# A change to a kernel

A Trainium2 kernel in Tile. Each change is traced through the code before it is run; then its result is given, and at the end why.

## The inputs

From the reference program:

~~~python
D_MODEL = 2048
BATCH = 1
SEQ = 256
DEPTH = 2
N_A_LAYERS = DEPTH // 2
N_B_LAYERS = DEPTH - N_A_LAYERS
EPS = 1e-6
GLA_HEADS = 4
GLA_KEY_DIM = D_MODEL // 2
GLA_VAL_DIM = D_MODEL
GLA_HEAD_K = GLA_KEY_DIM // GLA_HEADS
GLA_HEAD_V = GLA_VAL_DIM // GLA_HEADS
GLA_GATE_RANK = 16
GLA_GATE_NORMALIZER = 16.0
GLA_CHUNK = 64
MOBA_HEADS = 16
MOBA_HEAD_DIM = D_MODEL // MOBA_HEADS
MOBA_BLOCK = 256
MOBA_TOPK = 3
MOBA_Q_CHUNK = 32
REL_BUCKETS = 32
REL_MAX_DISTANCE = 128
FFN_HIDDEN = ((8 * D_MODEL // 3 + 255) // 256) * 256
CONV_WIDTH = 3
kernel_name = "yoco_gla_moba_convffn_t5bias"
_drawn_inputs = setup_inputs
def setup_inputs(seed: int = 0) -> dict:
    key = jax.random.key(seed)
    ks = jax.random.split(key, 21)
    f32 = jnp.float32
    def nrm(k, shape, scale):
        return jax.random.normal(k, shape, f32) * scale
    def gain(k, shape):
        return 1.0 + 0.02 * jax.random.normal(k, shape, f32)
    D, KD, VD, R = D_MODEL, GLA_KEY_DIM, GLA_VAL_DIM, GLA_GATE_RANK
    HD = MOBA_HEADS * MOBA_HEAD_DIM
    F = FFN_HIDDEN
    return {
        "x": nrm(ks[0], (BATCH, SEQ, D), 1.0),
        "gla_norm": gain(ks[1], (N_A_LAYERS, D)),
        "gla_w_in": nrm(ks[2], (N_A_LAYERS, D, 2 * KD + 2 * VD), D ** -0.5),
        "gla_gk_w1": nrm(ks[3], (N_A_LAYERS, D, R), D ** -0.5),
        "gla_gk_w2": nrm(ks[4], (N_A_LAYERS, R, KD), R ** -0.5),
        "gla_gk_b": nrm(ks[5], (N_A_LAYERS, KD), 0.1),
        "gla_o_norm": gain(ks[6], (N_A_LAYERS, GLA_HEAD_V)),
        "gla_w_out": nrm(ks[7], (N_A_LAYERS, VD, D), VD ** -0.5),
        "kv_norm": gain(ks[8], (D,)),
        "kv_w": nrm(ks[9], (D, 2 * HD), D ** -0.5),
        "k_norm_w": gain(ks[10], (MOBA_HEAD_DIM,)),
        "moba_norm": gain(ks[11], (N_B_LAYERS, D)),
        "moba_w_q": nrm(ks[12], (N_B_LAYERS, D, HD), D ** -0.5),
        "moba_q_norm": gain(ks[13], (N_B_LAYERS, MOBA_HEAD_DIM)),
        "moba_w_out": nrm(ks[14], (N_B_LAYERS, HD, D), HD ** -0.5),
        "rel_bias": nrm(ks[15], (REL_BUCKETS, MOBA_HEADS), 0.2),
        "ffn_norm": gain(ks[16], (DEPTH, D)),
        "ffn_w_up": nrm(ks[17], (DEPTH, D, 2 * F), D ** -0.5),
        "ffn_conv_w": nrm(ks[18], (DEPTH, CONV_WIDTH, 2 * F), CONV_WIDTH ** -0.5),
        "ffn_conv_b": nrm(ks[19], (DEPTH, 2 * F), 0.02),
        "ffn_w_down": nrm(ks[20], (DEPTH, F, D), F ** -0.5),
    }
def setup_inputs(seed=0):
    import zlib
    import numpy as np
    out = dict(_drawn_inputs(seed))
    spreads = {}
    factors = {'gla_o_norm': 4.389,
     'kv_norm': 8.0,
     'k_norm_w': 8.0,
     'moba_norm': 8.0,
     'moba_q_norm': 8.0,
     'ffn_norm': 3.051,
     'ffn_conv_b': 3.02,
     'rel_bias': 3.101}
    for name, (base, spread) in spreads.items():
        noise = np.random.default_rng([zlib.crc32(name.encode()), seed]).standard_normal(out[name].shape)
        drawn = base * np.exp(spread * noise) if base else spread * noise
        out[name] = __import__('jax').numpy.asarray(drawn.astype(out[name].dtype))
    for name, factor in factors.items():
        out[name] = (out[name] * factor).astype(out[name].dtype)
    return out
~~~

## The kernel

This version passes the check below. Parts that the changes do not touch are left out, as marked.

~~~python
import math
from contextlib import ExitStack, nullcontext
import concourse.bass as bass
import concourse.tile as tile
from concourse import mybir
from concourse._compat import with_exitstack
F32 = mybir.dt.float32
F32R = mybir.dt.float32r
I32 = mybir.dt.int32
AF = mybir.ActivationFunctionType
OP = mybir.AluOpType
AX = mybir.AxisListType
PSUM = bass.MemoryType.PSUM
DRAM = bass.MemoryType.DRAM
D = 2048
S = 256
KT = D // 128
NP = KT // 2
KD = 1024
VD = 2048
GH = 4
HV = VD // GH
MH = 16
F = 5632
FT = F // 128
EPS = 1e-6
NEG = -3.0e38
C_GN, C_KVN, C_MN, C_FN, C_ON, C_KN, C_QN, C_CW = 0, 16, 32, 48, 80, 84, 85, 86
C_CB = C_CW + 2 * 3 * 2 * FT
NC_COLS = C_CB + 2 * 2 * FT
def _order(text):
    return [(int(k.rstrip("+^")), k[len(k.rstrip("+^")):]) for k in text.split()]
LAG = 8
UP_LAG = (8, 11)
EARLY = (1, 3)
ASIDE = (5, 7, 9, 11, 13, 15, 16)
MADE = {5: 0, 17: (1, 4), 7: 1, 9: 2, 11: 3, 19: (4, 4), 13: 5, 15: 6, 16: 7, 12: 9, 14: 11, 10: 8, 8: 10, 18: 6, 6: 4}
FIRST = "0 1+ 2 3+ 4 5+ 7+ 6 9+ 11+ 8 13+ 15+ 10 16+ 17+ 18 19+ 12+ 14+ 20 21"
ORDERS = [[_order(FIRST), _order("0 2 4 6 1+ 3+ 5+ 7+ 9+ 11+ 13+ 18 15^ 14+ 16+ 17^ 19+ 12^ 10+ 8^ 20 21")],
          [_order(FIRST), _order("0 1+ 3+ 5+ 2 7+ 9+ 11+ 4 13^ 15+ 16+ 17^ 6+ 18^ 19+ 12^ 14+ 10^ 8+ 20 21")]]
def _tail(order):
    return min(3, len(order) - 1 - max(i for i, (_, seven) in enumerate(order) if seven))
class WeightStream:
    AHEAD = 2
    def __init__(self, tc, raw, parts):
        self.tc, self.nc, self.raw, self.parts = tc, tc.nc, raw, parts
        self.halves = []
        self.tiles, self.split = {}, {}
        self.n_dma = self.n_split = 0
        self.cuts, self.lead = {}, {}
        self.loads, self.holds, self.row = [], {}, None
        self.slot, self.first, self.x_low = None, None, None
    def _half(self, src, deep, far, home=""):
        self.halves.append((src, deep, far, home))
    @staticmethod
    def rows(w, g, c0, n=2048):
        return w[g, 128 * c0:128 * (c0 + n)].rearrange("(p c) -> p c", p=128)
    def add(self, w, g, cols, deep):
        for c0 in range(0, cols, 2048):
            n = min(2048, cols - c0)
            rows = self.rows(w, g, c0, n)
            for o in range(0, n, 1024):
                self._half(rows[:, o:o + 1024], deep, 7)
    def add_quads(self, w, g, order, parked):
        for i, (_, seven) in enumerate(order):
            rows = self.rows(w, g, 2048 * i)
            if seven:
                self._half(rows[:, 512:1024], True, 10)
                self._half(rows[:, 1024:2048], True, 10)
                for o in (0, 1024):
                    self._half(parked[g, i][:, o:o + 1024], True, 10, seven)
            else:
                for o in (0, 1024):
                    self._half(rows[:, o:o + 1024], True, 10)
    def buffer(self, name="wraw"):
        return self.raw.tile([128, 1024], F32, name=name, tag="half")
    def start(self, engine, dst, src):
        n = len(self.loads)
        with self.tc.issue_after(self.row) if self.row and n < 32 else nullcontext():
            d = engine.dma_start(dst, src)
        self.loads.append(d.ins)
        if engine is self.nc.sync:
            self.row = d.ins
        if n in self.holds:
            self.behind(d, self.holds[n])
        return d
    def behind(self, d, n):
        self.tc.add_manual_dep(d.ins, self.loads[n].name,
                               mybir.DependencyInfo(mybir.DependencyClass.Sync, mybir.DependencyReason.DATA))
    def _dma(self, upto):
        while self.n_dma < min(upto, len(self.halves)):
            n = self.n_dma
            src, _, _, home = self.halves[n]
            width = src.shape[1]
            t = self.slot([128, 1024], F32, "sums") if home == "^" else self.buffer("ahead" if home else "wraw")
            for a, b in self.cuts.get(n, ((0, width),)):
                self.load = self.start(self.nc.sync, t[:, a:b], src[:, a:b])
                for job in self.lead.get((n, a), ()):
                    job()
            self.tiles[n] = t[:, :width]
            self.n_dma += 1
    def prefetch(self, i):
        nc = self.nc
        while self.n_split < len(self.halves):
            n = self.n_split
            _, deep, far, _ = self.halves[n]
            if n > i + self.AHEAD + deep:
                break
            self._dma(n + 1)
            src = self.tiles.pop(n)
            hi = self.parts.tile([128, 1024], F32R, name="whi")
            lo = self.parts.tile([128, 1024], F32R, name="wlo")
            for a, b in ((0, 512), (512, 1024)) if n < 4 else ((0, src.shape[1]),):
                with self.tc.issue_after(self.first) if n + a else nullcontext():
                    self.high = nc.scalar.copy(hi[:, a:b], src[:, a:b])
                with nullcontext() if n + a else self.tc.issue_after(self.x_low):
                    self.low = nc.vector.tensor_sub(lo[:, a:b], src[:, a:b], hi[:, a:b].bitcast(F32))
            self.split[n] = (hi, lo)
            self.n_split += 1
            self._dma(n + 1 + far)
    def get(self, i, less=0):
        self.prefetch(i - less)
        return self.split.pop(i)
@with_exitstack
def trunk(ctx: ExitStack, tc: tile.TileContext, xT, cst, msk, w1p, w2a, w_k, w_qa, w_v2, w_v, w_gt, w_got2, w_got,
          w_up02, w_up0, w_dn0, w_kk, w_kv, w_mq2, w_mq, w_mot, w_up12, w_up1, w_dn1, rel, onehot, out):
    nc = tc.nc
    V, A, T = nc.vector, nc.scalar, nc.tensor
    keep = ctx.enter_context(tc.tile_pool(name="keep", bufs=1))
    big = ctx.enter_context(tc.tile_pool(name="big", bufs=32))
    raw = ctx.enter_context(tc.tile_pool(name="raw", bufs=10))
    parts = ctx.enter_context(tc.tile_pool(name="parts", bufs=4))
    tmp = ctx.enter_context(tc.tile_pool(name="tmp", bufs=6))
    small = ctx.enter_context(tc.tile_pool(name="small", bufs=2))
    acc_ps = ctx.enter_context(tc.tile_pool(name="acc_ps", bufs=3, space=PSUM))
    mis_ps = ctx.enter_context(tc.tile_pool(name="mis_ps", bufs=2, space=PSUM))
    dram = ctx.enter_context(tc.tile_pool(name="dram", bufs=1, space=DRAM))
    def slot(shape, dt, name):
        return big.tile(shape, dt, name=name, tag="slot")
    def temp(name, shape=(128, 2, S), dt=F32):
        return tmp.tile(list(shape), dt, name=name, tag="temp")
    def bank(name, shape):
        return mis_ps.tile(list(shape), F32, name=name, tag="bank")
    ws = WeightStream(tc, raw, parts)
    ahead = [[(g, i) for g, order in enumerate(orders) for i, (_, seven) in enumerate(order) if seven]
             for orders in ORDERS]
    parked = []
    for layer, todo in enumerate(ahead):
        t = dram.tile([len(todo), 128, 2048], F32, name=f"tsum{layer}")
        parked.append({at: t[n] for n, at in enumerate(todo)})
    plan = [(w_v2, 1, 16384), (w_k, 2, 8192), (w_qa, 2, 8192), (w_v, 2, 8192), (w_gt, 4, 8192), (w_got2, 1, 16384), (w_got, 2, 8192),
            (w_up02, 1, 16384), (w_up0, FT // 2 - 2, 8192), (w_dn0, 2, None),
            (w_mq2, 1, 16384), (w_mq, 2, 8192), (w_kk, 4, 8192), (w_kv, 4, 8192), (w_mot, 4, 8192),
            (w_up12, 1, 16384), (w_up1, FT // 2 - 2, 8192), (w_dn1, 2, None)]
    for w, groups, cols in plan:
        for g in range(groups):
            if cols:
                ws.add(w, g, cols, False)
            else:
                layer = int(w is w_dn1)
                ws.add_quads(w, g, ORDERS[layer][g], parked[layer])
    ws.slot = slot
    hs = [slot([128, 2, 2, S], F32, f"h{p}") for p in range(NP // 2)]
    h = [hs[p // 2][:, p % 2] for p in range(NP)]
    cs = keep.tile([128, NC_COLS], F32, name="cs")
    mk = keep.tile([128, 256], F32, name="mk")
    ones = keep.tile([128, 128], F32R, name="ones")
    one = keep.tile([128, 1], F32, name="one")
    kqw = keep.tile([128, 1], F32, name="kqw")
    mhalf = keep.tile([128, 8], F32, name="mhalf")
    V.memset(ones.bitcast(F32), 1.0)
    idle = slot([128, 512], F32R, "idle")
    nc.gpsimd.memset(idle.bitcast(F32), 0.0)
    junk = bank("junk", (128, 512))
    for _ in range(10):
        T.matmul(junk, ones, idle, start=True, stop=True)
    V.memset(one, 1.0)
    gn = keep.tile([128, KT], F32, name="gn")
    V.memset(mhalf, -0.5)
    def load_x(p):
        for i in range(2) if p == 0 else (slice(0, 2),):
            ws.start(nc.sync if p else A, h[p][:, i], xT[p].rearrange("a (b c) -> a b c", b=2)[:, i])
# ... lines 183 to 188 left out
    def load_rest():
        ws.holds.update((len(ws.loads) + i, 12) for i in range(4))
        ws.start(nc.sync, w1f.rearrange("a b c -> a (b c)"), w1p)
        ws.start(nc.sync, w2s, w2a)
        ws.start(nc.sync, cs, cst)
        ws.start(nc.sync, mk, msk)
# ... lines 195 to 200 left out
    def col(c):
        return gn[:, c - C_GN:c - C_GN + 1] if C_GN <= c < C_GN + KT else cs[:, c:c + 1]
    def make_xw(p, c, name):
        x = slot([128, 2, 2 * S], F32R, name)
        for i in range(2):
            n = col(c + 2 * p + i)
            if ws.x_low:
                hi = A.activation(x[:, i, :S], h[p][:, i, :], AF.Copy, scale=n)
                ws.first = ws.first or hi.ins
            else:
                V.tensor_scalar(x[:, i, :S], h[p][:, i, :], n, None, op0=OP.mult)
            low = V.scalar_tensor_tensor(x[:, i, S:], h[p][:, i, :], n, x[:, i, :S].bitcast(F32),
                                         op0=OP.mult, op1=OP.subtract)
            ws.x_low = ws.x_low or low.ins
        return x
    def add_squares(p, acc):
        if p == 0:
            A.activation(acc, h[p], AF.Square)
        else:
            sq = temp("hsq")
            A.activation(sq, h[p], AF.Square)
            V.tensor_add(acc, acc, sq)
    def rsqrt(dst, src, scale, shape):
        m = temp("rs_m", shape)
        V.tensor_scalar(m, src, scale, EPS, op0=OP.mult, op1=OP.add)
        y = temp("rs_y", shape)
        A.activation(y, m, AF.Ln)
        A.activation(y, y, AF.Exp, scale=-0.5)
        u = temp("rs_u", shape)
        A.activation(u, y, AF.Square)
        V.tensor_mul(u, u, m)
        V.tensor_scalar(u, u, -0.5, 1.5, op0=OP.mult, op1=OP.add)
        V.tensor_mul(dst, y, u)
    def spread_sum(ps, sq):
        halves_ = temp("sum_parts", dt=F32R)
        split(halves_[:, 0], halves_[:, 1], sq)
        for i in range(2):
            T.matmul(ps, ones, halves_[:, i], start=i == 0, stop=i == 1)
    def token_rstd(acc, columns):
        ps = bank("sum_h", (128, S + 2))
        V.tensor_add(acc[:, 0], acc[:, 0], acc[:, 1])
        spread_sum(ps[:, :S], acc[:, 0])
        n = S + 2 if columns else S
        if columns:
            sum_columns(ps[:, S:], acc)
        r = small.tile([128, S + 2], F32, name="rstd_h")
        rsqrt(r[:, :n], ps[:, :n], 1.0 / D, (128, n))
        return r[:, :S], r[:, S:]
    def sum_columns(ps, acc):
        for t in range(2):
            T.matmul(ps[:, t:t + 1], acc[:, 0, 128 * t:128 * t + 128], one, start=True, stop=True)
    def column_rstd(acc):
        ps = bank("sum_h", (128, 2))
        V.tensor_add(acc[:, 0], acc[:, 0], acc[:, 1])
        sum_columns(ps, acc)
        m, r = (small.tile([128, 2], F32, name=n) for n in ("mean_h", "col_h"))
        V.tensor_scalar(m, ps, 1.0 / D, EPS, op0=OP.mult, op1=OP.add)
        nc.gpsimd.tensor_tensor(r, m, mhalf[:, :2], op=OP.pow)
        return r
    cur = [0]
    later = []
    def after(steps, job):
        later.append((cur[0] + steps, job))
    def make_ahead(layer, w, steps):
        def work(at):
# ... lines 266 to 269 left out
            src = ws.rows(w, at[0], 2048 * at[1])
            for t, o in zip(two, (0, 1024)):
                with tc.issue_after(ws.load.ins):
                    nc.sync.dma_start(t, src[:, o:o + 1024])
            def turn(job):
                with tc.issue_after(ws.low.ins):
                    job()
            def store():
                for t, o in zip(two, (0, 1024)):
                    nc.gpsimd.dma_start(parked[layer][at][:, o:o + 1024], t)
            for i, job in enumerate(jobs):
                after(5 + i, lambda job=job: turn(job))
            after(8, store)
        for i, at in zip(steps, ahead[layer], strict=True):
            after(i, lambda at=at: work(at))
    def after_high():
        return tc.issue_after(ws.high.ins)
    def after_low():
        return tc.issue_after(ws.low.ins)
    def step(less=0):
        due = [job for at, job in later if at <= cur[0]]
        later[:] = [(at, job) for at, job in later if at > cur[0]]
        for job in due:
            job()
        halves_ = ws.get(cur[0], less)
        cur[0] += 1
        return halves_
    def gemm_tok(xs, groups=1):
        out_ = [acc_ps.tile([128, 2, 512], F32, name="acc") for _ in range(groups)]
# ... lines 299 to 312 left out
    def square(y, x, spread=False):
        def row(m, copy):
            xs_ = x[32 * m:32 * m + 32].rearrange("a t (n c b) -> a n t c b", c=4, b=32)
            for c in range(4):
                copy(y[32 * c:32 * c + 32, :, :, 32 * m:32 * m + 32], xs_[:, :, :, c])
        def row_behind(m):
            with after_high():
                row(m, A.copy)
        for m in range(4):
            if spread:
                after(2 + m, lambda m=m: row_behind(m))
            else:
                row(m, nc.gpsimd.tensor_copy)
    def squares(name, xs):
        x, y = slot([128, 2, 512], F32, name + "T"), slot([128, 4, S], F32, name)
        for t in range(2):
            with after_low():
                V.transpose(x[:, t], xs[t])
        square(y.rearrange("p n (t s) -> p n t s", t=2), x, True)
        return y
    def rows(xs):
        return lambda kt: xs[kt // 2][:, kt % 2, :]
    def bc(r):
        return r[:, None, :S].to_broadcast([128, 2, S])
    def split(dst_hi, dst_lo, src):
        A.copy(dst_hi, src)
        V.tensor_sub(dst_lo, src, dst_hi.bitcast(F32))
    class Norm:
        def __init__(self, c, name, rows=True, columns=False):
            self.c, self.name, self.rows, self.columns, self.xs = c, name, rows, columns, {}
            self.acc = keep.tile([128, 2, S], F32, name="acc_sq", tag="acc_sq")
        def operand(self, p):
            self.xs[p] = make_xw(p, self.c, self.name)
        def feed(self, p):
            self.operand(p)
            add_squares(p, self.acc)
        def close(self):
            if self.rows:
                self.rstd, self.col = token_rstd(self.acc, self.columns)
            else:
                self.col = column_rstd(self.acc)
    make_ahead(0, w_dn0, [24 + 9 * i for i in range(len(ahead[0]))])
    nrm = Norm(C_GN, "xw", columns=True)
    for p in range(2):
        nrm.operand(p)
# ... lines 358 to 362 left out
    def first_squares(p):
        with tc.issue_after(ws.high.ins):
            add_squares(p, nrm.acc)
# ... lines 366 to 369 left out
    def v_out(v, ps, n):
        r0, r1 = (n.col[:, t:t + 1] for t in range(2))
        A.activation(v[0][:, 0, :], ps[:, 0, :], AF.Copy, scale=r0)
        V.scalar_tensor_tensor(v[0][:, 1, :], ps[:, 0, :], r0, v[0][:, 0, :].bitcast(F32),
                               op0=OP.mult, op1=OP.subtract)
        A.activation(v[1], ps[:, 1, :], AF.Copy, scale=r1)
    def mix(out_, v, n, ph, pl, p1):
        vh, vl = v[0][:, 0, n:n + 128], v[0][:, 1, n:n + 128]
        T.matmul(out_, vh, ph, start=True, stop=False)
        T.matmul(out_, vh, pl, start=False, stop=False)
        T.matmul(out_, vl, ph, start=False, stop=False)
        T.matmul(out_[:, 128:], v[1][:, n:n + 128], p1, start=False, stop=True)
    w1s = [slot([128, 8, 128], F32R, f"w1s{i}") for i in range(2)]
    w2t = slot([81, KD], F32R, "w2t")
    zst = slot([81, S], F32R, "zst")
    for t in w1s + [w2t, zst]:
        ws.behind(nc.gpsimd.memset(t.bitcast(F32), 0.0), -1)
    smask = slot([128, 2 * S], F32, "smask")
    nc.gpsimd.memset(smask, 1.0)
    nc.gpsimd.memset(smask.rearrange("p (c j) -> p c j", j=64)[:, :, 0:1], 0.0)
    zaug = slot([17, S], F32, "zaug")
    nc.gpsimd.memset(zaug, 1.0)
    la = [slot([128, 2, 2 * S], F32, f"la{i}") for i in range(2)]
    ng = [slot([128, 2, 2 * S], F32, f"ng{i}") for i in range(2)]
    bt = [slot([128, 2, 2 * S], F32, f"bcum{i}") for i in range(2)]
    bcum = [bt[hd // 2][:, hd % 2].rearrange("p (a b) -> p a b", a=2) for hd in range(GH)]
    def gate_rank():
        zps = bank("z", (128, 512))
        for kt in range(KT):
            T.matmul(zps, w1s[kt // 8][:, kt % 8, :], xs(kt), start=kt == 0, stop=kt == KT - 1)
        zt, zl = temp("zt", (16, S)), temp("zl", (16, S))
        A.copy(zt, zps[:16, S:])
        A.copy(zl, zps[32:48, :S])
        V.tensor_add(zt, zt, zl)
        V.tensor_add(zt, zt, zps[:16, :S])
        V.tensor_mul(zaug[:16, :], zt, nrm.rstd[:16, :S])
        A.copy(zst[0:17], zaug)
        A.copy(zst[32:49], zaug)
        V.tensor_sub(zst[64:81], zaug, zst[0:17].bitcast(F32))
    def gate_logits(hd):
        gp = bank("gk", (128, 2, S))
        for i in range(2):
            T.matmul(gp[:, i, :], w2t[:, (2 * hd + i) * 128:(2 * hd + i + 1) * 128], zst,
                     start=True, stop=True)
        gp = gp.rearrange("p a b -> p (a b)")
        A.activation(la[hd // 2][:, hd % 2], gp, AF.Abs)
        A.activation(ng[hd // 2][:, hd % 2], gp, AF.Relu, scale=-1.0 / 16.0)
    def gate_decay(i):
        A.activation(la[i], la[i], AF.Exp, scale=-1.0)
        A.activation(la[i], la[i], AF.Ln, bias=1.0)
        V.scalar_tensor_tensor(la[i], la[i], -1.0 / 16.0, ng[i], op0=OP.mult, op1=OP.subtract)
        for j in range(2):
            V.tensor_tensor_scan(bt[i][:, j], smask, la[i][:, j], 0.0, OP.mult, OP.add)
    def gate_split():
        for i in range(2):
            split(w1s[i][:, :, :16], w1s[i][:, :, 32:48], w1f[:, 8 * i:8 * i + 8, :])
        A.copy(w2t[0:17], w2s)
        A.copy(w2t[64:81], w2s)
        V.tensor_sub(w2t[32:49], w2s, w2t[0:17].bitcast(F32))
    after(12, gate_split)
# ... lines 430 to 436 left out
    def chunks(t):
        return t.rearrange("p a (c j) -> p a c j", j=64)
    def tiles(t):
        return t.rearrange("p a (c j) -> p a c j", j=128)
    kie, qq, dec = [], [], []
    def turned(ps, name, scale):
        us = [temp(name, (128, 512)) for _ in range(2)]
        for t in range(2):
            with after_high():
                A.activation(us[t], ps[:, t, :], AF.Copy, scale=scale[:, t:t + 1])
        return squares(name, us)
    def key(hd, k):
        b = bcum[hd]
        d = small.tile([128, 2, 4], F32, name="dec", bufs=4)
# ... lines 451 to 457 left out
        with after_low():
            V.tensor_mul(ke[:, :, :, 0, :], tiles(k), tiles(eb))
        A.copy(ke[:, :, :, 1, 64:], ke[:, :, :, 0, 64:])
        db = temp("db")
        V.tensor_sub(chunks(db), last.to_broadcast([128, 2, 4, 64]), chunks(b))
        A.activation(db, db, AF.Exp)
        V.tensor_mul(ke[:, :, :, 1, :64], tiles(k)[:, :, :, :64], tiles(db)[:, :, :, :64])
        V.tensor_mul(qk[:, :, 384:448], ke[:, :, 0, 1, :64], d[:, :, 1:2].to_broadcast([128, 2, 64]))
        V.tensor_mul(qk[:, :, 448:512], k[:, :, 64:128], db[:, :, 64:128])
        kie.append(ke)
        qq.append(qk)
        dec.append(d)
    def key_turn(g, ps):
        y = turned(ps, "k", nrm.col)
        for i in range(2):
            after(LAG + i, lambda i=i: key(2 * g + i, y[:, 2 * i:2 * i + 2]))
    for g in range(2):
        ps = gemm_tok(xs)
        after(0, lambda g=g, ps=ps: key_turn(g, ps))
# ... lines 477 to 495 left out
    def gla_values(hd):
# ... lines 497 to 499 left out
        for c in range(2):
            op = bank("oT", (128, 2, S))
            for i in range(2):
                n = (2 * c + i) * 128
                mix(op[:, i, :], v, n, attr[:, hd % 2, 0], attr[:, hd % 2, 1], at[:, 256:384])
            A.copy(o[:, 2 * c:2 * c + 2, :], op)
            A.activation(sq[:, 2 * c:2 * c + 2, :], op, AF.Square)
        V.tensor_add(sq[:, 0:2, :], sq[:, 0:2, :], sq[:, 2:4, :])
        V.tensor_add(sq[:, 0, :], sq[:, 0, :], sq[:, 1, :])
        heads[hd]["o"], heads[hd]["sq"] = o, sq
    def gla_norm(hd):
        sq = heads[hd].pop("sq")
        rp = bank("sum_o", (128, S))
        spread_sum(rp, sq[:, 0, :])
        r = rstd_o[:, hd, :]
        rsqrt(r, rp, 1.0 / HV, (128, S))
        heads[hd]["r"] = r
    def query(hd, q):
        eb = temp("eb")
        with after_high():
            A.activation(eb, bcum[hd], AF.Exp)
        qk = qq[hd]
        with after_low():
            V.tensor_mul(qk[:, :, :S], q, eb)
        A.copy(qk[:, :, 256:320], qk[:, :, 128:192])
        V.tensor_mul(qk[:, :, 320:384], qk[:, :, 192:256], dec[hd][:, :, 2:3].to_broadcast([128, 2, 64]))
        for lag, job in ((2, gla_scores), (9 if hd == 3 else 4, gla_values), (11 if hd == 3 else 6, gla_norm)):
            after(lag, lambda job=job, hd=hd: job(hd))
    qcol = small.tile([128, 2], F32, name="qcol", bufs=1)
    def query_turn(g, ps):
        if g == 0:
            V.tensor_scalar(qcol, nrm.col, 1.0 / 16.0, None, op0=OP.mult)
        y = turned(ps, "q", qcol)
        for i in range(2):
            after(LAG + i, lambda i=i: query(2 * g + i, y[:, 2 * i:2 * i + 2]))
    for g in range(2):
        ps = gemm_tok(xs)
        after(0, lambda g=g, ps=ps: query_turn(g, ps))
    for hd in (2, 3):
        ps = gemm_tok(xs)
        after(0, lambda hd=hd, ps=ps: v_out(vg[hd], ps, nrm))
    go = {}
    def gate_out(p, g):
        hd, c = p // 2, p % 2
        with after_low():
            V.tensor_mul(g, g, bc(heads[hd]["r"]))
        for i in range(2):
            V.scalar_tensor_tensor(g[:, i, :], heads[hd]["o"][:, 2 * c + i, :], col(C_ON + 2 * c + i),
                                   g[:, i, :], op0=OP.mult, op1=OP.mult)
        gx = slot([128, 2, 2 * S], F32R, "go")
        split(gx[:, :, :S], gx[:, :, S:], g)
        go[p] = gx
    def gate_turn(g, ps):
        us = [temp("g", (128, 512)) for _ in range(2)]
        for t in range(2):
            A.activation(us[t], ps[:, t, :], AF.Silu, scale=nrm.col[:, t:t + 1])
        y = squares("gate", us)
        for i in range(2):
            after(LAG + i, lambda i=i: gate_out(2 * g + i, y[:, 2 * i:2 * i + 2]))
    for g in range(4):
        ps = gemm_tok(xs)
        after(0, lambda g=g, ps=ps: gate_turn(g, ps))
    def project(xs, kts, norms, two):
        def join(p, y):
            with after_low():
                V.tensor_add(h[p], h[p], y)
            for n in norms:
                n.feed(p)
        def turn(g, ps):
            y = squares("out", [ps[:, t, :] for t in range(2)])
            for i in range(2):
                after(LAG + i, lambda i=i: join(2 * g + i, y[:, 2 * i:2 * i + 2]))
# ... lines 572 to 580 left out
    aside = dram.tile([2, len(ASIDE), 128, 768], F32R, name="aside")
    def room(k, hid_k, kept):
        n = len(combos)
        if n % 4 < 3:
            rooms.append(slot([128, 4, 2, 128], F32R, "comb"))
            combos[k] = [(rooms[-1][:, f, 0], rooms[-1][:, f, 1]) for f in range(3)]
        else:
            combos[k] = [(c[:, 3, 0], c[:, 3, 1]) for c in rooms[-3:]]
        combos[k].append((hid_k[:, 0, 128:S], hid_k[:, 0, S + 128:]) if kept else
                         (rooms[-1][:, 3, 0], rooms[-1][:, 3, 1]))
        return rooms[-1] if n % 4 < 3 else None
    def sums(halves_):
        (a0, a1), (b0, b1) = halves_
        t = temp("comb", (128, 4, 128))
        V.tensor_add(t[:, 0], a1, b1)
        V.tensor_sub(t[:, 1], t[:, 0], a0)
        V.tensor_sub(t[:, 2], a0, a1)
        V.tensor_sub(t[:, 3], b0, t[:, 1])
        return t
    def combine(k, hid_k, halves_, kept=True):
        own = room(k, hid_k, kept) if k not in combos else rooms_of[k]
        t = sums(halves_)
        if own is not None and not kept:
            return split(own[:, :, 0], own[:, :, 1], t)
        if own is not None:
            split(own[:, 0:3, 0], own[:, 0:3, 1], t[:, 0:3])
        else:
            for f in range(3):
                split(*combos[k][f], t[:, f])
        split(*combos[k][3], t[:, 3])
    def put_aside(layer, k, hid_k, halves_):
        t = sums(halves_)
        c = slot([128, 3, 2, 128], F32R, "aside")
        split(c[:, :, 0], c[:, :, 1], t[:, 0:3])
        nc.gpsimd.dma_start(aside[layer, ASIDE.index(k)], c.rearrange("a b c d -> a (b c d)"))
        split(hid_k[:, 0, 128:S], hid_k[:, 0, S + 128:], t[:, 3])
    def take_back(layer, k, hid_k):
        own = room(k, hid_k, True)
        nc.gpsimd.dma_start(own[:, 0:3].rearrange("a b c d -> a (b c d)"), aside[layer, ASIDE.index(k)])
    def combine_parts(k, hid, kept):
        t = temp("whole")
        with tc.issue_after(ws.low.ins):
            V.tensor_add(t, hid[k][:, :, :S], hid[k][:, :, S:])
        combine(k, hid[k], [(t[:, i, :128], t[:, i, 128:]) for i in range(2)], kept)
    def ffn(layer, nrm, then):
# ... lines 626 to 630 left out
        def turn_up(g, ps):
            x = slot([128, 2, 512], F32, "uT")
            us = [temp("up", (128, 512)) for _ in range(2)]
            for t in range(2):
                with after_high():
                    A.activation(us[t], ps[:, t, :], AF.Copy, scale=nrm.col[:, t:t + 1])
                with after_low():
                    V.transpose(x[:, t], us[t])
            y = slot([128, 2, 2, S], F32, "up")
            square(y.rearrange("p j i (t s) -> p (j i) t s", t=2), x, g < 19)
            for jj in range(2):
                after(UP_LAG[jj], lambda jj=jj: conv(g, jj, y[:, jj]))
# ... lines 643 to 658 left out
        def gate(g, jj, au):
            with after_high():
                A.activation(au[:, 0, :], au[:, 0, :], AF.Silu)
            with after_low():
                V.tensor_mul(au[:, 0, :], au[:, 0, :], au[:, 1, :])
            if jj == 0:
                hid.append(slot([128, 2, 2 * S], F32R, "hid"))
            split(hid[g][:, jj, :S], hid[g][:, jj, S:], au[:, 0, :])
            whole[jj] = (au[:, 0, :128], au[:, 0, 128:])
            if jj and (g in EARLY or g in ASIDE):
                two = [whole[0], whole[1]]
                after(1, lambda: combine(g, hid[g], two) if g in EARLY else put_aside(layer, g, hid[g], two))
# ... lines 671 to 677 left out
    def down(layer, hid, ready, jobs):
        sevens = [{k for k, seven in order if seven} for order in ORDERS[layer]]
        done = set(EARLY)
        for b, order in enumerate(ORDERS[layer]):
# ... lines 682 to 695 left out
            low = acc_ps.tile([128, 2, 512], F32, name="acc")
            p = {2: low[:, 0], 3: low[:, 1], 4: bank("p4", (128, 512)), 8: bank("p8", (128, 512))}
            left = dict.fromkeys(range(1, 9), 0)
            for k, seven in order:
# ... lines 700 to 702 left out
            def prods(*todo):
                w = step()
                for n, _, _ in todo:
                    if n not in p:
                        two = acc_ps.tile([128, 2, 512], F32, name="acc")
                        p.update({n: two[:, 0], {1: 6, 5: 7}[n]: two[:, 1]})
                for xi, wi in ((0, 0), (1, 0), (0, 1)):
                    for n, x, f in todo:
                        left[n] -= 1
                        T.matmul(p[n], x[xi], w[wi][:, 512 * f:512 * f + 512], start=n not in begun, stop=left[n] == 0)
                        begun.add(n)
            def part(k, i, t):
                x = hid[k][:, i, 128 * t:]
                return x[:, :128], x[:, S:S + 128]
            def comb(k, f):
                return combos[k][f]
# ... lines 719 to 742 left out
    def u_sums(p, r):
        u3 = temp("u3", (128, 512))
        if r is None:
            r = [temp(f"c{i}", (128, 512)) for i in (0, 1)] + [u3, temp("c3", (128, 512))]
            A.copy(r[0], p[1])
            V.tensor_add(r[1], r[0], p[6])
            V.tensor_add(u3, r[1], p[7])
# ... lines 750 to 752 left out
        u2 = temp("u2", (128, 512))
        A.copy(u2, p[1])
        V.tensor_add(r[0], r[0], p[1])
        V.tensor_add(u2, u2, p[6])
# ... lines 757 to 763 left out
    hscr = dram.tile([2, 128, D], F32, name="hscr")
    def turn_h(p):
        x = temp("hT", (128, 2, 8, 32))
        with tc.issue_after(ws.low.ins):
            V.transpose(x.rearrange("p i q b -> p (i q b)"), h[p].rearrange("p i s -> p (i s)"))
        to = hscr.rearrange("t (q a) d -> a (t q) d", a=32)
        for m in range(4):
            for i in range(2):
                c0 = 256 * p + 128 * i + 32 * m
                with tc.issue_after(ws.load.ins):
                    nc.sync.dma_start(to[:, :, c0:c0 + 32], x[32 * m:32 * m + 32, i])
    def last_down(hid):
        def ready(b, p):
            r = []
            for t in range(2):
                for c in range(2):
                    x = temp("res", (128, 512))
                    nc.gpsimd.dma_start(x, hscr[t, :, 1024 * b + 512 * c:1024 * b + 512 * c + 512])
                    r.append(x)
            u_sums(p, r)
            def end(c, ns):
                for t, n in enumerate(ns):
                    x = r[2 * t + c]
                    V.tensor_add(x, x, p[n])
                    c0 = 1024 * b + 512 * c
                    (A if n == 8 else nc.sync).dma_start(out[t, :, c0:c0 + 512], x)
            return end
        down(1, hid, ready, {})
    hspill = dram.tile([NP, 128, 2 * S], F32, name="hspill")
    def park(p):
        nc.gpsimd.dma_start(hspill[p], h[p].rearrange("a b c -> a (b c)"))
    def first_down(hid, nrm):
        rscr = dram.tile([4, 2, 2, 32, 4, 256], F32, name="rscr")
# ... lines 797 to 814 left out
        def store(q, xs):
            for f in range(2):
                for m in range(4):
                    with tc.issue_after(ws.load.ins):
                        nc.sync.dma_start(rscr[q // 2, f, :, :, m].rearrange("c b x -> b c x"),
                                          xs[f][32 * m:32 * m + 32].rearrange("b (c x) -> b c x", c=2))
        def fetch(q):
            sums_back[q] = y = temp("rsum", (128, 512))
            with tc.issue_after(ws.load.ins):
                nc.sync.dma_start(y.rearrange("p (m x) -> p m x", m=4),
                                  rscr[q // 2, :, :, :, :, 128 * (q % 2):128 * (q % 2) + 128]
                                  .rearrange("f c b m x -> (f c b) m x"))
        def back(q):
            x = h[q].rearrange("p i (t m a) -> p (i t) m a", t=2, a=32)
            V.tensor_add(x, x, sums_back[q].rearrange("p (m f a) -> p f m a", m=4, a=32))
        def load_back(m):
            hs[m] = slot([128, 2, 2, S], F32, "h")
            for q in (2 * m, 2 * m + 1):
                h[q] = hs[m][:, q % 2]
                nc.gpsimd.dma_start(h[q], hspill[q].rearrange("a (b c) -> a b c", b=2))
        jobs = {}
        for i, job, n in ((0, load_back, 0), (0, load_back, 1), (4, back, 0), (4, back, 1), (5, back, 2), (5, back, 3),
                          (5, nrm.feed, 0), (7, nrm.feed, 1), (9, nrm.feed, 2), (11, nrm.feed, 3),
                          (15, load_back, 2), (16, load_back, 3)):
            jobs.setdefault(i, []).append(lambda job=job, n=n: job(n))
        def last_back(q):
            back(q)
            nrm.feed(q)
        down(0, hid, ready, {1: jobs})
        after(10, nrm.close)
    n_ffn = Norm(C_FN, "xw", rows=False)
    project(rows(go), KT, [n_ffn], True)
    for p in range(NP):
        after(6 + 2 * p, lambda p=p: park(p))
    n_q = Norm(C_MN, "xw", rows=False, columns=True)
    ffn(0, n_ffn, lambda hid: first_down(hid, n_q))
    with tc.issue_after(ws.low.ins):
        V.scalar_tensor_tensor(kqw, col(C_KN), 128.0 ** -0.5, col(C_QN), op0=OP.mult, op1=OP.mult)
    bias = []
    bscr = dram.tile([MH, 384], F32, name="bscr")
    def bias_rows():
        oh = slot([32, 384], F32, "oh")
        rl = small.tile([32, MH], F32, name="rl", bufs=1)
        nc.gpsimd.dma_start(oh, onehot)
        nc.gpsimd.dma_start(rl, rel)
        def rows_():
            bp = bank("biasrow", (MH, 384))
            T.matmul(bp, rl, oh, start=True, stop=True)
            brow = temp("brow", (MH, 384))
            A.copy(brow, bp)
            V.memset(brow[:, 0:127], NEG)
            after(2, lambda: nc.gpsimd.dma_start(bscr, brow))
        after(3, rows_)
    def bias_tile(g):
        t = slot([128, 4, S], F32, "bias")
        s = bscr[:]
        nc.gpsimd.dma_start(t, bass.AP(tensor=s.tensor, offset=s.offset + 4 * g * 384,
                                       ap=[[1, 128], [384, 4], [1, S]]))
        bias.append(t)
    qkscr = dram.tile([8, 4, 32, 4, 256], F32, name="qkscr")
    turns = iter(range(8))
    def head_norm(ps, name):
        t_, sq = slot([128, 4, 4, 2, 32], F32, name), slot([128, 2, 512], F32, "hsq")
        x, y = slot([128, 4, 256], F32, name + "T"), slot([128, 1024], F32, name)
        n = next(turns)
        for t in range(2):
            r = n_q.col[:, t:t + 1]
            A.activation(sq[:, t, :], ps[:, t, :], AF.Square, scale=r)
            A.activation(t_[:, :, :, t].rearrange("p c n b -> p n c b"),
                         ps[:, t, :].rearrange("p (n c b) -> p n c b", c=4, b=32), AF.Copy, scale=r)
        ss = small.tile([128, 8], F32, name="ss")
        V.tensor_reduce(ss.rearrange("p (h t) -> p t h", t=2), sq.rearrange("p t (h d) -> p t h d", d=128),
                        axis=AX.X, op=OP.add)
        V.tensor_scalar(ss, ss, 1.0 / 128, EPS, op0=OP.mult, op1=OP.add)
        rr, step = small.tile([128, 8], F32, name="rr"), small.tile([128, 8], F32, name="rstep")
        u = t_.rearrange("p c n t b -> p (n t) c b")
        def root():
            with after_high():
                if not qf[1:]:
                    A.preload_act_table_set("natural_log_exp_and_others")
                A.activation(rr, ss, AF.Ln)
                A.activation(rr, rr, AF.Exp, scale=-0.5)
        def scale():
            with after_low():
                V.scalar_tensor_tensor(step, rr, -0.5, rr, op0=OP.mult, op1=OP.mult)
                V.tensor_mul(step, step, ss)
                V.scalar_tensor_tensor(rr, step, 1.5, rr, op0=OP.add, op1=OP.mult)
                V.tensor_mul(u, u, rr[:, :, None, None].to_broadcast([128, 8, 4, 32]))
        def turn_squares():
            flat, x_ = t_.rearrange("p c n t b -> p (c n t b)"), x.rearrange("p c x -> p (c x)")
            for i in (0, 512):
                with after_low():
                    V.transpose(x_[:, i:i + 512], flat[:, i:i + 512])
        def store():
            for m in range(4):
                with tc.issue_after(ws.load.ins):
                    nc.sync.dma_start(qkscr[n, :, :, m].rearrange("c b x -> b c x"), x[32 * m:32 * m + 32])
        def load():
            with tc.issue_after(ws.load.ins):
                nc.sync.dma_start(y, qkscr[n].rearrange("c b m x -> (c b) (m x)"))
# ... lines 915 to 920 left out
    def tokens(x):
        return x.rearrange("p n (m i) -> p n m i", i=32)
    def query_part(y, c, whole, halves_):
        heads_ = y[:, 2 * c:2 * c + 2]
        hi, lo = halves_[:, :, 0, :], halves_[:, :, 1, :]
        with after_high():
            A.activation(tokens(whole[:, 2 * c:2 * c + 2, :]), heads_[:, :, 0], AF.Copy, scale=kqw)
            A.activation(tokens(hi), heads_[:, :, 1], AF.Copy, scale=kqw)
        with after_low():
            for i in range(2):
                a, b = (x[:, i].rearrange("p (m i) -> p m i", i=32) for x in (lo, hi.bitcast(F32)))
                V.scalar_tensor_tensor(a, heads_[:, i, 1], kqw, b, op0=OP.mult, op1=OP.subtract)
    def key_part(y, c, halves_):
        heads_ = y[:, 2 * c:2 * c + 2].rearrange("p n t m i -> p (n t) m i")
        hi, lo = (halves_[:, i].rearrange("p n (t m i) -> p (n t) m i", t=2, i=32) for i in range(2))
        with after_high():
            A.copy(hi, heads_)
        with after_low():
            V.tensor_sub(lo, heads_, hi.bitcast(F32))
    qf, kf, ox = [], [], []
    pts = [None] * MH
    p0s, p1s = [], []
    def softmax(hd):
        (q0, q1), (k0, k1) = qf[hd // 4], kf[hd // 4]
        q1, k1 = q1[hd // 2 % 2][:, hd % 2], k1[hd // 2 % 2][:, :, hd % 2]
        sp = bank("s", (128, 384))
        T.matmul(sp[:, 0:128].rearrange("p (m i) -> p m i", i=32), q0[:, hd % 4, :], k0[:, hd % 4, 0],
                 start=True, stop=True)
        for i, (a, b) in enumerate(((0, 0), (0, 1), (1, 0))):
            T.matmul(sp[:, 128:384], q1[:, a, :], k1[:, b, :], start=i == 0, stop=i == 2)
        s = temp("s", (128, 384))
        st = small.tile([128, 4], F32, name="st")
# ... lines 953 to 964 left out
    turned = dram.tile([MH, 12, 32, 128], F32, name="turned")
    def turn(hd):
        t = slot([128, 2, 384], F32, "pT")
        with tc.issue_after(ws.low.ins):
            V.transpose(t[:, 0], pts[hd])
        to = turned[hd].rearrange("f b (m a) -> m b f a", a=32)
        for m in range(4):
            nc.gpsimd.dma_start(to[m], t[32 * m:32 * m + 32, 0].rearrange("b (f a) -> b f a", a=32))
        nc.gpsimd.dma_start(t[:, 1].rearrange("k (j q) -> k j q", j=3),
                            turned[hd].rearrange("(j f) b q -> (f b) j q", f=4))
        pts[hd] = t[:, 1]
    def weights(hd):
        tp = pts[hd]
        if hd % 8 == 0:
            p1s.append(slot([128, 8, 128], F32, "p1"))
        if hd % 2 == 0:
            p0s.append(slot([128, 2, 2, S], F32R, "p0"))
        with tc.issue_after(ws.high.ins):
            split(p0s[-1][:, hd % 2, 0], p0s[-1][:, hd % 2, 1], tp[:, :256])
            A.copy(p1s[-1][:, hd % 8], tp[:, 256:])
    def values(v, p):
        op = bank("o", (128, 2, S))
        for i in range(2):
            hd = 2 * p + i
            p0 = p0s[p][:, i]
            mix(op[:, i, :], v, (hd % 4) * 128, p0[:, 0], p0[:, 1], p1s[hd // 8][:, hd % 8])
        o = slot([128, 2, 2 * S], F32R, "ox")
        split(o[:, :, :S], o[:, :, S:], op)
        ox.append(o)
    xkv = []
    make_ahead(1, w_dn1, [6, 14, 22, *range(80, 123, 6), *range(128, 291, 9)])
    after(8, bias_rows)
    for g, at in enumerate((20, 21, 28, 29)):
        after(at, lambda g=g: bias_tile(g))
# ... lines 999 to 1002 left out
    def query(g, ps):
        y = head_norm(ps, "q")
        if g % 2 == 0:
            q8.append(slot([128, 8, 128], F32, "q0"))
        q1 = slot([128, 4, 2, 128], F32R, "q1")
        f = (q8[-1][:, g % 2 * 4:g % 2 * 4 + 4], (q1[:, 0:2], q1[:, 2:4]))
        qf.append(f)
        for c in range(2):
            after(13 + c, lambda y=y, c=c, f=f: query_part(y, c, f[0], f[1][c]))
# ... lines 1012 to 1015 left out
        after(0, lambda g=g, ps=ps: query(g, ps))
# ... lines 1017 to 1023 left out
            def part(y=y, c=c, k1=k1):
                k1.append(slot([128, 2, 2, S], F32R, f"k1{c}"))
                key_part(y, c, k1[c])
# ... lines 1027 to 1044 left out
def _chunks(w):
    import numpy as np
    g, _, n = w.shape
    full = n // 2048 * 2048
    body = w[:, :, :full].reshape(g, 128, full // 2048, 2048).transpose(0, 2, 1, 3).reshape(g, -1)
    return np.ascontiguousarray(np.concatenate([body, w[:, :, full:].reshape(g, -1)], axis=1))
def _groups(w, width):
    k, n = w.shape
    return _chunks(w.reshape(k // 128, 128, n // width, width).transpose(2, 1, 0, 3)
                   .reshape(n // width, 128, -1))
def _both_groups(w):
    k, _ = w.shape
    return _chunks(w.reshape(k // 256, 2, 128, 2, 512).transpose(2, 0, 3, 1, 4).reshape(1, 128, -1))
def _quads(w, orders):
    import numpy as np
    k, n = w.shape
    q = w.reshape(k // 256, 2, 128, n // 1024, 2, 512).transpose(3, 2, 0, 1, 4, 5)
    q = np.stack([q[..., 0, 0, :], q[..., 0, 1, :], q[..., 1, 1, :], q[..., 1, 0, :]], axis=3)
    rows_ = []
    for g, order in enumerate(orders):
        n_tail = _tail(order)
        body = np.concatenate([q[g][:, k][:, [1, 0, 2, 3] if seven else [0, 1, 2, 3]].reshape(128, -1)
                               for k, seven in order[:-n_tail]], axis=1)
        tail = q[g][:, [k for k, _ in order[-n_tail:]]]
        tail = tail[:, :, [0, 3, 1, 2]].reshape(128, n_tail, 2, 2, 512).transpose(0, 2, 1, 3, 4)
        rows_.append(np.concatenate([body, tail.reshape(128, -1)], axis=1))
    return _chunks(np.stack(rows_))
def _interleaved(w):
    k, n = w.shape
    return w.reshape(k, 2, n // 256, 128).transpose(0, 2, 1, 3).reshape(k, n)
def _buckets():
    import numpy as np
    d = np.arange(256)
    big = 16 + (np.log(np.maximum(d, 1).astype(np.float32) / np.float32(16))
                / np.float32(math.log(8.0)) * np.float32(16)).astype(np.int32)
    b = np.where(d < 16, d, np.minimum(big, 31))
    oh = np.zeros((32, 384), np.float32)
    oh[b, 127 + d] = 1.0
    return oh
def kernel(**inputs):
    import numpy as np
    import concourse.bacc as bacc
    from concourse.bass_utils import run_bass_kernel_spmd
    a = {k: np.asarray(v) for k, v in inputs.items()}
    def cols(v):
        return np.ascontiguousarray(v.reshape(-1, 128).T)
    def slab(t):
        return np.ascontiguousarray(t.reshape(NP, 2, 128, S).transpose(0, 2, 1, 3)).reshape(NP, 128, 2 * S)
    cst = np.concatenate(
        [cols(a["gla_norm"][0]), cols(a["kv_norm"]), cols(a["moba_norm"][0]), cols(a["ffn_norm"][0]),
         cols(a["ffn_norm"][1]), cols(a["gla_o_norm"][0]), cols(a["k_norm_w"]), cols(a["moba_q_norm"][0])]
        + [cols(a["ffn_conv_w"][l]) for l in range(2)] + [cols(a["ffn_conv_b"][l]) for l in range(2)], axis=1)
    win = a["gla_w_in"][0]
    i = np.arange(128)
    msk = np.concatenate([np.eye(128, dtype=np.float32),
                          (i[None, :] >= i[:, None]).astype(np.float32)], axis=1)
    arrays = {
        "xT": slab(np.ascontiguousarray(a["x"][0].T)),
        "cst": np.ascontiguousarray(cst),
        "msk": np.ascontiguousarray(msk),
        "w1p": np.ascontiguousarray(a["gla_gk_w1"][0].reshape(KT, 128, 16).transpose(1, 0, 2)).reshape(128, -1),
        "w2a": np.ascontiguousarray(np.concatenate([a["gla_gk_w2"][0], a["gla_gk_b"]], axis=0)),
        "w_k": _groups(win[:, KD:2 * KD], 512),
        "w_qa": _groups(win[:, :KD], 512),
        "w_v2": _both_groups(win[:, 2 * KD:2 * KD + VD // 2]),
        "w_v": _groups(win[:, 2 * KD + VD // 2:2 * KD + VD], 512),
        "w_gt": _groups(win[:, 2 * KD + VD:], 512),
        "w_got2": _both_groups(a["gla_w_out"][0][:, :1024]),
        "w_got": _groups(a["gla_w_out"][0][:, 1024:], 512),
        "w_up02": _both_groups(_interleaved(a["ffn_w_up"][0])[:, :1024]),
        "w_up0": _groups(_interleaved(a["ffn_w_up"][0])[:, 1024:], 512),
        "w_dn0": _quads(a["ffn_w_down"][0], ORDERS[0]),
        "w_kk": _groups(a["kv_w"][:, :D], 512),
        "w_kv": _groups(a["kv_w"][:, D:], 512),
        "w_mq2": _both_groups(a["moba_w_q"][0][:, :1024]),
        "w_mq": _groups(a["moba_w_q"][0][:, 1024:], 512),
        "w_mot": _groups(a["moba_w_out"][0], 512),
        "w_up12": _both_groups(_interleaved(a["ffn_w_up"][1])[:, :1024]),
        "w_up1": _groups(_interleaved(a["ffn_w_up"][1])[:, 1024:], 512),
        "w_dn1": _quads(a["ffn_w_down"][1], ORDERS[1]),
        "rel": np.ascontiguousarray(a["rel_bias"]),
        "onehot": _buckets(),
    }
    nc = bacc.Bacc("TRN2", target_bir_lowering=False, num_devices=1, dynamic_dma_scratch_size=2048)
    args = [nc.dram_tensor(n, v.shape, mybir.dt.from_np(v.dtype), kind="ExternalInput").ap()
            for n, v in arrays.items()]
    args.append(nc.dram_tensor("out_0_dram", (2, 128, D), F32, kind="ExternalOutput").ap())
    with tile.TileContext(nc, schedule_with_timeline_sim=True) as tc:
        trunk(tc, *args)
    r = run_bass_kernel_spmd(nc, [arrays], core_ids=[0])
    y = np.asarray(r.results[0]["out_0_dram"])
    return np.ascontiguousarray(y.reshape(1, S, D))
~~~

## The check

Each version is built for the chip and then run in the instruction-level simulator with its race detector on. The run must end, and the outputs must be finite and agree with the reference within bounds. A version can fail by a data race, a semaphore race, a deadlock, NaN or inf, wrong values, a read of memory that it has not written, or a refusal by the build. The simulator fills memory that was never written with NaN and refuses most reads of bytes that still belong to an earlier tile. Tile gives a tile its slot at its first write; tiles of one tag take their slots in the order in which the code first writes them, while other ready work may be reordered; a deadlock over slots is found when the kernel is built.

## Change 1, to the kernel above

~~~diff
--- before.py
+++ after.py
@@ -123,7 +123,7 @@
         return self.split.pop(i)
 @with_exitstack
 def trunk(ctx: ExitStack, tc: tile.TileContext, xT, cst, msk, w1p, w2a, w_k, w_qa, w_v2, w_v, w_gt, w_got2, w_got,
-          w_up02, w_up0, w_dn0, w_kk, w_kv, w_mq2, w_mq, w_mot, w_up12, w_up1, w_dn1, rel, onehot, out):
+          w_up02, w_up0, w_dn0, w_kk, w_kv, w_mq2, w_mq, w_mot, w_up12, w_up1, w_dn1, rel, out):
     nc = tc.nc
     V, A, T = nc.vector, nc.scalar, nc.tensor
     keep = ctx.enter_context(tc.tile_pool(name="keep", bufs=1))
@@ -853,16 +853,13 @@
     bias = []
     bscr = dram.tile([MH, 384], F32, name="bscr")
     def bias_rows():
-        oh = slot([32, 384], F32, "oh")
-        rl = small.tile([32, MH], F32, name="rl", bufs=1)
-        nc.gpsimd.dma_start(oh, onehot)
+        rl = small.tile([MH, 32], F32, name="rl", bufs=1)
         nc.gpsimd.dma_start(rl, rel)
         def rows_():
-            bp = bank("biasrow", (MH, 384))
-            T.matmul(bp, rl, oh, start=True, stop=True)
             brow = temp("brow", (MH, 384))
-            A.copy(brow, bp)
-            V.memset(brow[:, 0:127], NEG)
+            nc.gpsimd.memset(brow, NEG)
+            for bucket, d0, d1 in _buckets():
+                nc.gpsimd.tensor_copy(brow[:, 127 + d0:127 + d1], rl[:, bucket:bucket + 1].to_broadcast([MH, d1 - d0]))
             after(2, lambda: nc.gpsimd.dma_start(bscr, brow))
         after(3, rows_)
     def bias_tile(g):
@@ -1074,13 +1071,12 @@
     return w.reshape(k, 2, n // 256, 128).transpose(0, 2, 1, 3).reshape(k, n)
 def _buckets():
     import numpy as np
-    d = np.arange(256)
+    d = np.arange(257)
     big = 16 + (np.log(np.maximum(d, 1).astype(np.float32) / np.float32(16))
                 / np.float32(math.log(8.0)) * np.float32(16)).astype(np.int32)
-    b = np.where(d < 16, d, np.minimum(big, 31))
-    oh = np.zeros((32, 384), np.float32)
-    oh[b, 127 + d] = 1.0
-    return oh
+    b = np.where(d < 16, d, np.minimum(big, 31)).tolist()
+    starts = [d for d in range(257) if d in (0, 256) or b[d] != b[d - 1]]
+    return [(b[d0], d0, d1) for d0, d1 in zip(starts, starts[1:])]
 def kernel(**inputs):
     import numpy as np
     import concourse.bacc as bacc
@@ -1122,8 +1118,7 @@
         "w_up12": _both_groups(_interleaved(a["ffn_w_up"][1])[:, :1024]),
         "w_up1": _groups(_interleaved(a["ffn_w_up"][1])[:, 1024:], 512),
         "w_dn1": _quads(a["ffn_w_down"][1], ORDERS[1]),
-        "rel": np.ascontiguousarray(a["rel_bias"]),
-        "onehot": _buckets(),
+        "rel": np.ascontiguousarray(a["rel_bias"].T),
     }
     nc = bacc.Bacc("TRN2", target_bir_lowering=False, num_devices=1, dynamic_dma_scratch_size=2048)
     args = [nc.dram_tensor(n, v.shape, mybir.dt.from_np(v.dtype), kind="ExternalInput").ap()
~~~

### Trace

1. The hunks, in order.
- Hunk 1 drops the argument `onehot` from `trunk`; `rel` and `out` move up one place.
- Hunk 2 removes `oh` (tag "slot"), its DMA, the PSUM tile `bp` (tag "bank"), the matmul, `A.copy` and `V.memset`. `rl` changes from [32, 16] to [16, 32]. It adds a GpSimd memset of `brow` [16, 384] (tag "temp") and GpSimd copies from broadcast columns of `rl`.
- Hunk 3 makes `_buckets` return (bucket, d0, d1) triples.
- Hunk 4 transposes `rel` to (16, 32) and drops "onehot" from `arrays`.

2. Argument order. `args` follows `arrays.items()` and then appends the output: `w_dn1`, `rel`, `out`. The new signature ends `w_dn1, rel, out`. The names `onehot` and `oh` appear in no other printed line.

3. `_buckets` by hand. `d` is 0..256 and `b` has 257 entries. For d < 16, b = d. For d ≥ 16, `big` = 16 + int(16·ln(d/16)/ln 8), where 16/ln 8 = 7.694.
- d = 16 gives 16; d = 17 gives 0.47 and d = 18 gives 0.91, both bucket 16. d = 19 gives 1.32, bucket 17.
- d = 64 gives 10.67, bucket 26.
- d = 112 gives 14.97, bucket 30; d = 113 gives 15.04, bucket 31. From there the `minimum` holds 31 up to 256.

In the comprehension `d in (0, 256)` is tested first, so `b[-1]` plays no part at d = 0. `starts` is 0, 1, ..., 16, 19, ..., 113, 256. The first triples are (0, 0, 1) and (1, 1, 2), a middle one is (16, 16, 19), the last is (31, 113, 256). The `.tolist()` makes the buckets Python ints. The ranges tile 0..255 without gap or overlap, with the same float32 formula as before.

4. Values in columns 127..382. The old row was `bp[h, j]` = Σ_b `rl[b, h]`·`oh[b, j]`, that is `rel_bias[b[d], h]` at j = 127 + d. The new `rl[h, bucket]` is `rel_bias.T[h, bucket]`, the same number, copied to columns 127 + d0 to 127 + d1 − 1. Trip one writes column 127, trip (16, 16, 19) writes 143..145, the last trip writes 240..382. The largest index is 382 < 384 and the largest bucket is 31 < 32. Columns 0..126 hold NEG in both versions.

5. Does column 383 differ? The old `oh` had no one in column 383, so the old value was 0.0. The new memset leaves NEG there. The reader is `ap=[[1, 128], [384, 4], [1, S]]`: partition p, row n, element s reads offset p + 384·n + s. The largest p + s is 127 + 255 = 382. Column 383 goes to `bscr` with the store and no `bias_tile` reads it. For g = 3 the last element is 12·384 + 3·384 + 382 = 6142 < 6144.

6. Who writes `brow` before the store? `nc.gpsimd.memset(brow, NEG)` covers all [16, 384], so `nc.gpsimd.dma_start(bscr, brow)` reads written bytes only. `rl` is filled whole by `nc.gpsimd.dma_start(rl, rel)`, (16, 32) into [16, 32], float32 on both sides, three steps before `rows_` is traced.

7. Legality. Every new operand lies in SBUF, so the bar on GpSimd touching PSUM is not met. The Trainium skill, "GPSIMD Engine Reference", lists `memset` and `tensor_copy` among this engine's operations. Both operands start at partition 0 with 16 partitions; dim 0 steps one row and the broadcast is a zero step along the free dim. Column starts are multiples of 4 bytes. Is a zero-step source, or a broadcast to width 1 (the first sixteen trips), accepted on this engine? The Trainium skill does not say; the printed code uses `to_broadcast` only on VectorE operands. This point remains an open risk of a build refusal, with no line showing a violation.

8. Order on GpSimd. The memset writes columns 127..382 and the copies overwrite them. The same skill page warns that consecutive instructions are no barrier between the eight cores, and states that each core's queue is served in order with core k on partitions 16k..16k+15. All accesses here sit on partitions 0..15, one core. Beyond that, all of them go through tile handles, and Tile records the write-after-write on `brow`, the read of `rl` after its DMA, and the store's read after the copies. The copies write disjoint columns. The `bscr` store is traced at step 8 + 3 + 2 = 13, the first `bias_tile` at step 20, so the DRAM tile's write precedes its reads in the trace.

9. Can the queue block itself? GpSimd's order is: DMA of `rl`, memset, 32 or fewer copies, store to `bscr`, the four `bias_tile` loads. The copies depend on the `rl` DMA, issued earlier, and on the memset.

10. Slot of `brow`, tag "temp", six slots. Its first write was `A.copy` on ScalarE; it is now the memset on GpSimd, at the same place in the trace, so the order of first writes in the tag is unchanged. While the memset awaits a slot, only earlier-traced temps can hold one. The release of `brow` is the same store as before. `brow` is written first in the new form no later in dependency terms, since it no longer needs `bp`.

11. Waits that leave with the removed block. The matmul waited on two DMAs and a "bank" slot; `A.copy` waited on the matmul; `V.memset` on the copy. No other tile relied on them for data. One fewer "slot" tile and one fewer "bank" tile shift the rotation of later tiles, and Tile re-derives each release from the accessors. Pressure on both tags falls. Removing the `start=True` matmul changes no other group: the printed groups each open with their own `start`.

12. Space. `rl` grows from 64 to 128 bytes per partition in `small`. The full total cannot be formed from the printed lines; the growth is 64 bytes at most.

13. The consumer of `bias` is in the left-out part of `softmax`; it receives the same numbers as before, by steps 4 and 5, now as exact copies.

14. Weighing. No certain fault was found. The values match in every column that is read, and the one changed column, 383, is out of the access pattern's reach. The riskiest new access is the broadcast `nc.gpsimd.tensor_copy` over the memset's bytes; its source is filled by `nc.gpsimd.dma_start(rl, rel)` and its order follows from the tracked tile `brow` on one core. A build refusal of that operand is the main residual risk, a slot deadlock from the changed schedule a smaller one. The version is expected to pass.

Verdict before the run: it passes the check (chance of passing: 84 in 100).

### Result

The version passed the check.

## Why change 1 passed

A near version read memory that it had not written, or went out of bounds:

~~~text
RuntimeError: Attempt to read data for sbuf tensor brow_10334 (id: 1868) accessed memory that's potentially conflicting with
  - rsum_10115 (line 141, id: 1825)
~~~

From that version to this one:

~~~diff
--- before.py
+++ after.py
@@ -858,5 +858,5 @@
         def rows_():
             brow = temp("brow", (MH, 384))
-            nc.gpsimd.memset(brow[:, 0:127], NEG)
+            nc.gpsimd.memset(brow, NEG)
             for bucket, d0, d1 in _buckets():
                 nc.gpsimd.tensor_copy(brow[:, 127 + d0:127 + d1], rl[:, bucket:bucket + 1].to_broadcast([MH, d1 - d0]))
~~~

The most fragile place is the store `nc.gpsimd.dma_start(bscr, brow)`, which reads all 384 columns of `brow`. The old `A.copy(brow, bp)` wrote the whole tile; the change removes it. The copies write `brow[:, 127 + d0:127 + d1]`, and the triples of `_buckets` run from d0 = 0 to d1 = 256, so they cover columns 127..382. Column 383 has a single writer, `nc.gpsimd.memset(brow, NEG)`.

In the short diff above, the near version has `nc.gpsimd.memset(brow[:, 0:127], NEG)`: columns 0..126 plus 127..382 make 383 of 384 columns. The store then reads column 383 on 16 partitions, bytes of the "temp" slot last held by `rsum_10115`, a `temp("rsum", (128, 512))` tile of the same tag. The message names both tiles but no instruction; `brow` is local to `rows_`, and that store is the only instruction there that reads it. The deciding rule is the check's, matched by the message: most reads of bytes that still belong to an earlier tile are refused, this store's read among them, whether or not the value is used later.

The kernel before change 1 had the same narrow `V.memset(brow[:, 0:127], NEG)`, protected by the full `A.copy`. Column 383 changes from 0.0 to NEG, and `ap=[[1, 128], [384, 4], [1, S]]` reaches column 127 + 255 = 382 at most. Behaviour on a chip: not run.

The trace in hindsight. Step 6 decided it, finding that the memset covers all [16, 384] before the store; step 5 had isolated column 383. Step 1 is false on one point: `rel` stands before `onehot` in the old signature and keeps its place, so only `out` moves up; step 2 gives the new order correctly and nothing later rests on the slip. Step 9's list of GpSimd's work is incomplete: it leaves out the `store` DMAs of `make_ahead`, the first of which fall at step 14, between the `bscr` store and the `bias_tile` loads. The result settles, for the build and simulator, step 7's doubt over the zero-step and width-1 source on GpSimd, and the slot deadlock weighed in steps 10 and 14. Step 10 rested partly on left-out lines of `work`, step 13 on the left-out part of `softmax`, and step 2 covered printed lines only. Step 14 named the broadcast copy as the riskiest access; the near version shows the store's read of column 383 as the place that breaks.

To carry over. When a change replaces a whole-tile write with piecewise writes, list the columns each piece covers and compare them with the full extent that the next DMA of that tile reads, including columns that nothing consumes later.
